# A change to a kernel

A Trainium2 kernel in raw Bass. Each change is traced through the code before it is run; then its result is given, and at the end why.

## The inputs

From the reference program:

~~~python
D_MODEL = 1024
BATCH = 1
SEQ = 512
DEPTH = 1
DEC_BATCH = 8
DEC_SEQ = 1
PAST_LEN = 4096
PAGE_SIZE = 128
W_CONF = D_MODEL // 2
CONF_K = 31
POOL_WINDOWS = (2, 4, 8, 16)
N_POOL_GROUPS = 4
W_POOL = D_MODEL // 2
POOL_GW = W_POOL // N_POOL_GROUPS
POOL_OUT_GW = D_MODEL // N_POOL_GROUPS
POOL_BUF = 15
W_SC = D_MODEL // 2
SC_K = 3
N_BRANCH = 3
SPLIT_SIZES = (W_CONF, W_CONF, W_POOL, W_SC, W_SC, W_SC, D_MODEL, D_MODEL, D_MODEL)
D_IN = 2 * W_CONF + W_POOL + 3 * W_SC + N_BRANCH * D_MODEL
N_GROUPS = 4
EXP_PER_GROUP = 4
N_EXPERTS = N_GROUPS * EXP_PER_GROUP
TOP_K_INNER = 2
D_FF_EXPERT = D_MODEL // 2
EPS = 1e-6
kernel_name = "hybrid_conv_pool_shortconv_hmoe_step"
~~~

The reference program's inputs, by name, type and shape:

~~~text
x_prompt: float32 [1, 512, 1024]
x_sample: float32 [8, 1, 1024]
state_conf: float32 [1, 8, 30, 512]
state_pool: float32 [1, 8, 15, 512]
state_sconv: float32 [1, 8, 2, 512]
c_prompt: float32 [1, 1024]
c_sample: float32 [8, 1024]
w_ada: float32 [1, 1024, 6144]
b_ada: float32 [1, 6144]
norm1_g: float32 [1, 1024]
norm2_g: float32 [1, 1024]
final_g: float32 [1024]
w_in: float32 [1, 1024, 6144]
conf_dw: float32 [1, 31, 512]
conf_dw_b: float32 [1, 512]
conf_ln_g: float32 [1, 512]
conf_ln_b: float32 [1, 512]
conf_pw: float32 [1, 512, 1024]
pool_w: float32 [1, 4, 128, 256]
pool_scale: float32 [1, 1024]
sc_dw: float32 [1, 3, 512]
sc_out: float32 [1, 512, 1024]
w_o: float32 [1, 1024, 1024]
router_g: float32 [1, 1024, 4]
router_g_b: float32 [1, 4]
router_e: float32 [1, 1024, 16]
router_e_b: float32 [1, 16]
exp_w1: float32 [1, 16, 1024, 512]
exp_w3: float32 [1, 16, 1024, 512]
exp_w2: float32 [1, 16, 512, 1024]
~~~

## The kernel

This version passes the check below. Parts that the changes do not touch are left out, as marked.

~~~python
from contextlib import ExitStack
import numpy as np
import concourse.bass as bass
from concourse import mybir
ALU = mybir.AluOpType
ACT = mybir.ActivationFunctionType
AX = mybir.AxisListType
F32 = mybir.dt.float32
F32R = mybir.dt.float32r
BF16 = mybir.dt.bfloat16
I32 = mybir.dt.int32
P = 128
D = 1024
KD = D // P
NP = 512
ND = 8
NT = NP + ND
HT = NT // 2
NTILE = NP // P + 1
W = D // 2
KW = W // P
# ... lines 22 to 27 left out
EG = 4
NE = NG * EG
FF = D // 2
KF = FF // P
EPS = 1e-6
COLS = 512
G_ADA = 6 * D // COLS
G_IN = DIN // COLS
RAW = 6
SPLIT = 4
QUARTER = 1024
TURN = 12
G_NAT = 2
G_HEAD = 4
G_GAP = 2
ITEMS = [("a", g) for g in range(G_NAT, G_HEAD)] + [("z", 0), ("z", 1)]
for _g in range(G_ADA - G_GAP - G_HEAD):
    ITEMS += [("a", G_HEAD + _g), ("z", 2 + _g)]
ITEMS += [("z", _g) for _g in range(2 + G_ADA - G_GAP - G_HEAD, G_IN)]
A_AT = {g: ITEMS.index(("a", g)) for g in range(G_NAT, G_ADA - G_GAP)}
Z_AT = [ITEMS.index(("z", g)) for g in range(G_IN)]
N_HEAD = 4 * (G_HEAD - G_NAT)
N_MIX = 4 * len(ITEMS)
N_APART = 2
C_LO = 32
N_WO = N_MIX + 9
N_EXP = N_WO + 8
MAX_TILES = NE + 2 * NT // P
LISTED = MAX_TILES + 1
# ... lines 57 to 63 stand in the diff
R_BIAS = 41
N_PARAM = 45
def trunk_step(nc, x_prompt, x_sample, state_conf, state_pool, state_sconv, c_prompt, c_sample, w_ada,
               b_ada, norm1_g, norm2_g, final_g, w_in, conf_dw, conf_dw_b, conf_ln_g, conf_ln_b, conf_pw,
               pool_w, pool_scale, sc_dw, sc_out, w_o, router_g, router_g_b, router_e, router_e_b, exp_w1,
               exp_w3, exp_w2, y_prompt, y_sample, conf_p, conf_s, pool_p, pool_s, sconv_p, sconv_s):
    mod_dram = nc.dram_tensor("mod_rows", [ND + 1, 3 * D], F32, kind="Internal").ap()
    h2_dram = nc.dram_tensor("h2_rows", [NT, D], F32, kind="Internal").ap()
    y_dram = nc.dram_tensor("expert_rows", [MAX_TILES * P, D], F32, kind="Internal").ap()
    ctx = ExitStack()
    with ctx:
        def sb(name, shape, dt=F32):
            return ctx.enter_context(nc.sbuf_tensor(name, shape, dt))
        def sem(name):
            return ctx.enter_context(nc.semaphore(name))
        raw = sb("raw", [P, RAW, QUARTER])
        w_hi = sb("w_hi", [P, SPLIT, QUARTER], F32R)
        w_lo = sb("w_lo", [P, SPLIT, QUARTER], F32R)
        hT_hi = sb("hT_hi", [P, KD, NT], F32R)
        hT_lo = sb("hT_lo", [P, KD, NT], F32R)
        region_a = sb("region_a", [P, 3 * KD * NT])
        region_b = sb("region_b", [P, 13500])
        pT = sb("pT", [P, KW, N_PARAM])
        confT = sb("confT", [P, KW, ND, CK - 1])
        poolT = sb("poolT", [P, KW, ND, PB])
        sconvT = sb("sconvT", [P, KW, ND, SK - 1])
        cT = sb("cT", [P, KD, C_LO + 16], F32R)
        fold = sb("fold", [C_LO + 16, ND + 1])
        scaleT = sb("scaleT", [P, KD, ND + 1])
        shiftT = sb("shiftT", [P, KD, ND + 1])
        ident = sb("ident", [P, P])
        ones_w = sb("ones_w", [P, P])
        before = sb("before", [P, P], BF16)
        ones16 = sb("ones16", [P, P], BF16)
        sums = sb("sums", [P, 4, 2 * NTILE])
# ... lines 99 to 116 left out
        ps = ctx.enter_context(nc.psum_tensor("ps", [P, 8, 512], F32))
# ... lines 118 to 160 left out
        gates = carve(region_a, 0, 3 * KD, NT)
        x1 = carve(region_a, 0, NTILE, D)
        bvec = carve(region_a, 5120, 5, D)
        G2, FG, G1, SH2, SC2 = range(5)
# ... lines 165 to 168 left out
        xnT = carve(region_b, 4280, KD, NP)
        nat_place = [region_b[:, at:at + QUARTER] for at in (2048, 3072, 8376, 9400, 10424, 11448, 12472)]
        nat_place.append(region_a[:, 9728:9728 + QUARTER])
        UA, UB, UC = CK - 1 + NT, PB + NT, SK - 1 + NT
        ua = carve(region_b, 0, KW, UA)
        va = carve(region_b, 2200, KW, NT)
        ub = carve(region_b, 4280, KW, UB)
        pooled = carve(region_b, 6420, KW, NT)
        uc = carve(region_b, 8500, KW, UC)
        sbr = carve(region_b, 10588, KW, NT)
        squares = carve(region_b, 0, KW, NT)
        rstdT = carve(region_b, 4280, NT)
# ... lines 181 to 184 left out
        sq_row = carve(region_b, 4096, D)
# ... lines 186 to 191 left out
        g2_dec = carve(region_b, 11264, D)
        late_raw = [raw[:, (N_EXP - N_APART + c) % RAW, :] for c in range(6)]
        yg = [[carve(region_b, at + D * n, D) for n in range(2)] for at in (9216, 0, 5120)] + [late_raw[0:2], late_raw[2:4]]
# ... lines 195 to 199 left out
        g2_rows = g2_dec[0:ND + 1, :]
# ... lines 201 to 204 left out
        tmp_a = sb("tmp_a", [P, UB])
        tmp_b = sb("tmp_b", [P, UB])
        sig = pooled[:, 2:4, :]
        rcount = sb("rcount", [P, 16])
        begun = carve(tmp_a, 0, CHOICES, LISTED + 1)
        in_tile = carve(tmp_a, 260, CHOICES * LISTED // 2).bitcast(BF16).rearrange("p (c m) -> p c m", m=LISTED)
        tile_parts = carve(tmp_b, 0, CHOICES * LISTED).bitcast(BF16).rearrange("p (c a m) -> p c a m", a=2, m=LISTED)
        tile_start = carve(tmp_b, 260, LISTED + 1)
# ... lines 213 to 254 left out
        ssq_ready = sem("ssq_ready")
        root_ready = sem("root_ready")
        ms_ready = sem("ms_ready")
# ... lines 258 to 265 left out
        conv_ready = sem("conv_ready")
# ... lines 267 to 315 left out
        rows_summed = sem("rows_summed")
# ... lines 317 to 328 left out
        x2_ready = sem("x2_ready")
        out_ready = sem("out_ready")
# ... lines 331 to 359 left out
        last_row, is_last, share_part, slot_e = (carve(region_b, route_at[0] - 2 * NTILE * (NE - 1 - n), 2, NTILE) for n in range(4))
# ... lines 361 to 363 left out
        def rows(i):
            return P if i < NP // P else ND
        def halves(m):
            return ps[:, 2 * m:2 * m + 2, 0:HT]
        def split(ap):
            return ap.rearrange("p (h t) -> p h t", h=2)
# ... lines 370 to 394 left out
        def _(sp):
# ... lines 396 to 413 left out
            for i in range(NP // P):
# ... lines 415 to 417 left out
            for n in range(N_MIX):
# ... lines 419 to 421 left out
                elif n == N_HEAD + RAW:
                    sp.wait_ge(ssq_ready, NTILE)
# ... lines 424 to 443 left out
            for b, w in enumerate((sc_out, conf_pw)):
# ... lines 445 to 508 left out
            up_weights(8, exp_w1, expert_of(slice(1, 2)), None)
# ... lines 510 to 518 left out
            for n, i in enumerate(END_ORDER):
                sp.wait_ge(out_ready, n + 1)
                dst = y_prompt[0, i * P:(i + 1) * P, :] if i < NP // P else y_sample.rearrange("b t d -> (b t) d")
                sp.dma_start(dst, x1[0:rows(i), i, :]).then_inc(out_stored, 16)
        @block.tensor
        def _(pe):
# ... lines 525 to 539 left out
            def ada_quarter(n, bank):
# ... lines 541 to 543 left out
                for k in range(2):
                    kk = 2 * q + k
                    pe.matmul(ps[0:C_LO + 16, bank, :], cT[:, kk, :], hi[:, k, :], start=(kk == 0), stop=False)
                    m = pe.matmul(ps[0:C_LO + 16, bank, :], cT[:, kk, :], lo[:, k, :], start=False, stop=(kk == KD - 1))
                m.then_inc(quarter_used, 1)
            def turn_x(k, bank):
                for i in range(NP // P):
                    t = pe.transpose(ps[:, bank, i * P:(i + 1) * P], x_in[:, i, k * P:(k + 1) * P], ident[:, :])
                t.then_inc(xT_done, 1)
            def turn_params():
                pe.wait_ge(ld_rows, 16 * len(row_loads))
                for c in range(KW):
                    cs = slice(c * P, (c + 1) * P)
# ... lines 557 to 584 left out
            def turn_mod(g, bank, at):
# ... lines 586 to 589 left out
                for k in range(4):
                    o = at + 9 * k
                    part = mod[:, (4 * g + k) * P:(4 * g + k + 1) * P]
                    if g < G_NAT:
                        t = pe.transpose(ps[:, bank, o:o + 9], part[0:ND + 1, :], ident[0:ND + 1, 0:ND + 1])
                    else:
                        t = pe.matmul(ps[:, bank, o:o + 9], part, fold[:, :], start=True, stop=True)
# ... lines 597 to 624 left out
            def z_quarter(g, q):
# ... lines 626 to 628 left out
                for m in range(4):
                    ms = slice(m * P, (m + 1) * P)
# ... lines 631 to 638 left out
                    for k in range(2):
# ... lines 640 to 643 left out
                        for w, x, start, stop in ((hi, hT_hi, first, False), (hi, hT_lo, False, False), (lo, hT_hi, False, final)):
                            for h in range(2):
                                mm = pe.matmul(ps[:, 2 * m + h, 0:HT], w[:, k, ms], x[:, kk, h * HT:(h + 1) * HT], start=start, stop=stop)
                    if q == 3 and m < 3:
                        mm.then_inc(z_done, 1)
                mm.then_inc(quarter_used, 1)
            for i in range(G_HEAD - G_NAT, len(ITEMS)):
                kind, g = ITEMS[i]
                if kind == "a":
                    pe.wait_ge(set_free[2], 1 + sum(at < i for at in Z_AT))
                    if g - G_HEAD < 3:
                        turn_states(g - G_HEAD)
                for q in range(4):
                    if kind == "a":
                        ada_quarter(4 * i + q, 4)
                    else:
                        z_quarter(g, q)
            unit = [0]
            def next_set():
                s = unit[0] % 4
                pe.wait_ge(set_free[s], 1 + G_IN + unit[0] // 4)
                unit[0] += 1
                return s
            def product(s, lhs, rhs, n):
                for k in range(n):
                    for h in range(2):
                        mm = pe.matmul(ps[:, 2 * s + h, 0:HT], lhs(k), rhs(k)[:, h * HT:(h + 1) * HT], start=(k == 0), stop=(k == n - 1))
                return mm.then_inc(mix_done, 1)
            def raw_weights(n, k):
# ... lines 673 to 680 stand in the diff
                t = pe.transpose(ps[0:23, 2 * s + 1, c * P:(c + 1) * P], ub[:, c, UB - 23:UB], ident[:, :])
            t.then_inc(mix_done, 1)
            s = next_set()
            pe.wait_ge(branch_c, KW)
            for c in range(KW):
                t = pe.transpose(ps[0:10, 2 * s, c * P:(c + 1) * P], uc[:, c, UC - 10:UC], ident[:, :])
            t.then_inc(mix_done, 1)
            pe.wait_ge(branch_b, len(WINDOWS))
            w = raw_weights(N_MIX, 4)
            for j in range(KD):
                g = j // 2
                product(next_set(), lambda k: w[:, g, (j % 2) * P:(j % 2 + 1) * P], lambda k: pooled[:, g, :], 1)
            pe.wait_ge(sq_ready, 1)
            product(next_set(), lambda k: ones_w[:, :], lambda k: squares[:, k, :], KW)
            for t in range(2 * KD):
                n = N_MIX + 1 + t // 2
                if t == 0:
                    pe.wait_ge(sbr_lo_done, KW)
                if t % 2 == 0:
                    pe.wait_ge(lo_done, splits(n))
                s = next_set()
                w_h, w_l = split_weights(n, KW)
                for k in range(KW):
                    kk = k + (KW if t < KD else 0)
                    if t == KD:
                        pe.wait_ge(va_lo_done, k + 1)
                    for w, x, start, stop in ((w_h, hT_hi, k == 0, False), (w_h, hT_lo, False, False), (w_l, hT_hi, False, k == KW - 1)):
                        for h in range(2):
                            mm = pe.matmul(ps[:, 2 * s + h, 0:HT], w[:, k, (t % 2) * P:(t % 2 + 1) * P], x[:, kk, h * HT:(h + 1) * HT], start=start, stop=stop)
                mm.then_inc(unit_done(12 + t)[0], 1)
            def w_o_part(out, i, q, k, w):
                n = rows(i)
# ... lines 713 to 716 left out
            for q in range(4):
                pe.wait_ge(lo_done, splits(N_WO + q))
                for k in range(2):
# ... lines 720 to 723 left out
                    for i in range(NTILE):
                        mm = w_o_part(ps[0:rows(i), i, :], i, q, k, split_weights(N_WO + q, 2))
                mm.then_inc(quarter_used, 1)
            def w_o_tile(i):
                if i >= 2:
                    pe.wait_ge(t_ready, i - 1)
                for q in range(4):
                    pe.wait_ge(lo_done, splits(N_WO + 4 + q))
                    for k in range(2):
                        mm = w_o_part(ps[0:rows(i), 5 + i % 2, :], i, q, k, split_weights(N_WO + 4 + q, 2))
# ... lines 734 to 737 left out
            def router_turn(i):
                n = rows(i)
# ... lines 740 to 745 left out
            def router_logits(i):
                n = rows(i)
# ... lines 748 to 780 left out
            for i in range(NTILE):
                for j in range(i + 1):
                    n = rows(j)
                    pe.matmul(ps[:, 7, i * NE:(i + 1) * NE], (before if j == i else ones16)[0:n, :], oh[0:n, j, :], start=(j == 0), stop=(j == i))
            for j in range(NTILE):
                n = rows(j)
# ... lines 787 to 790 left out
            for t in range(NTILE):
                n = rows(t)
# ... lines 793 to 800 left out
            def list_tokens():
                pe.wait_ge(tokens_marked, 3)
                for c in range(CHOICES):
                    n = rows(c % NTILE)
                    t = pe.matmul(ps[:, 7, 0:2 * LISTED], in_row[0:n, c, :], tile_parts[0:n, c, :, :].rearrange("p a m -> p (a m)"), start=(c == 0), stop=(c == CHOICES - 1))
                t.then_inc(tokens_found, 1)
            def up(c, j, bank, x=(xgT_hi, xgT_lo), quarters=range(4)):
                for q in quarters:
# ... lines 809 to 811 left out
                    for k in range(2):
                        kk = 2 * q + k
                        mm = three(ps[:, bank, :], (x[0][:, kk, :], x[1][:, kk, :]), (hi[:, k, :], lo[:, k, :]), kk == 0, kk == KD - 1)
                    mm.then_inc(quarter_used, 1)
            def down(c, j):
                for q in range(KF):
# ... lines 818 to 820 left out
                    for h in range(2):
                        hs = slice(h * COLS, (h + 1) * COLS)
# ... lines 823 to 875 left out
            def turn_shares(i):
                n = rows(i)
                out = ps[:, 0, i * P:(i + 1) * P] if i < NP // P else ps[:, 2, 0:P]
# ... lines 879 to 889 left out
            for p, (i, bank) in enumerate(zip(END_ORDER, END_BANK)):
                n = rows(i)
                if p == 4:
                    pe.wait_ge(x2_ready, 1)
                if i not in END_EARLY:
                    pe.wait_ge(pair_ready[i - 1], 32)
                    pe.wait_ge(diag_ready, 2 * i)
                    for k in range(2):
                        for h in range(2):
                            pe.matmul(ps[0:n, bank + h, :], diag[0:n, 2 * (i - 1) + k, 0:n], yg[i][k][0:n, h * COLS:(h + 1) * COLS], start=(k == 0), stop=False)
                for h in range(2):
                    if i == 0:
                        pe.wait_ge(y_out_done, last + 2 + h)
                    mm = pe.matmul(ps[:, bank + h, :], from_last[:, i * P:(i + 1) * P], y_t[:, h * COLS:(h + 1) * COLS], start=(i in END_EARLY), stop=True)
                mm.then_inc(rows_summed, 1)
        @block.scalar
        def _(act):
            steps = [0]
            def link(ins):
                steps[0] += 1
                ins.then_inc(act_step, 1)
                act.wait_ge(act_step, steps[0])
# ... lines 912 to 924 left out
            act.activation(sums[:, 2, NTILE:NTILE + 1], sums[:, 1, NTILE:NTILE + 1], ACT.Sqrt).then_inc(act_warm, 1)
# ... lines 926 to 929 left out
            for n, i in enumerate((4, 0, 1, 2, 3)):
                act.wait_ge(x_landed[i], 16)
                if n:
                    act.wait_ge(ssq_ready, n)
                act.activation(square_junk[0:rows(i), :], x_in[0:rows(i), i, :], ACT.Square, accum_out=sums[0:rows(i), 0, i:i + 1]).then_inc(ssq_ready, 1)
            act.wait_ge(ms_ready, 1)
            act.activation(sums[:, 2, 0:NTILE], sums[:, 1, 0:NTILE], ACT.Sqrt).then_inc(root_ready, 1)
# ... lines 937 to 939 left out
            def input_sampled(half):
                act.wait_ge(scaleT_ready, half + 1)
                act.wait_ge(hT_raw, half + 1)
                ks = slice(4 * half, 4 * half + 4)
                act.activation(hT_hi[:, ks, NP:NT], dec_in[:, ks, :], ACT.Copy).then_inc(hT_hi_done, 1)
            def input_prompt(k):
                act.activation(hT_hi[:, k, 0:NP], xnT[:, k, :], ACT.Identity, bias=shiftT[:, k, ND:ND + 1], scale=scaleT[:, k, ND:ND + 1]).then_inc(hT_hi_done, 1)
# ... lines 947 to 982 left out
            for i in range(G_HEAD - G_NAT, len(ITEMS)):
# ... lines 984 to 988 left out
                for m in range(4):
# ... lines 990 to 992 left out
                    if g == 0:
                        act.activation(split(ua[:, m, CK - 1:UA]), halves(m), ACT.Copy).then_inc(set_free[m], 1)
                    elif g == 1:
                        if m >= 2:
                            act.wait_ge(z_dve, m - 1)
                        act.activation(split(sig[:, m % 2, :]), halves(m), ACT.Sigmoid).then_inc(set_free[m], 1)
                    elif g == 2:
                        act.activation(split(ub[:, m, PB:UB]), halves(m), ACT.Copy).then_inc(set_free[m], 1)
                    elif g == 3:
                        act.activation(split(uc[:, m, SK - 1:UC]), halves(m), ACT.Copy).then_inc(set_free[m], 1)
                    elif g == 4:
                        act.activation(split(sbr[:, m, :]), halves(m), ACT.Copy).then_inc(set_free[m], 1)
                    else:
                        act.activation(split(gates[:, 4 * (g - 6) + m, :]), halves(m), ACT.Sigmoid).then_inc(set_free[m], 1)
# ... lines 1007 to 1020 left out
            for n, (own, last, new_p, new_s) in enumerate(((CK - 1, CK - 2, conf_p, conf_s), (PB, PB - 1, pool_p, pool_s), (SK - 1, SK - 2, sconv_p, sconv_s))):
# ... lines 1022 to 1025 left out
            for c in range(KW):
                s = act.activation(squares[:, c, :], va[:, c, :], ACT.Square)
# ... lines 1028 to 1030 left out
            act.wait_ge(ms_ready, 2)
            act.activation(tmp_b[:, 0:NT], tmp_a[:, 0:NT], ACT.Sqrt).then_inc(root_ready, 1)
            for c in range(KW + 1):
                if c < KW:
                    act.wait_ge(normed, c + 1)
                    act.activation(va[:, c, :], va[:, c, :], ACT.Silu, bias=pT[:, c, R_LB:R_LB + 1], scale=pT[:, c, R_LG:R_LG + 1]).then_inc(branch_a, 1)
                if c:
                    act.wait_ge(branch_a, c)
                    act.activation(hT_hi[:, c - 1, :], va[:, c - 1, :], ACT.Copy).then_inc(va_hi_done, 1)
            for q in range(5, 9):
                hi(N_MIX + q)
            for p, j in enumerate(MERGE_ORDER):
# ... lines 1043 to 1051 left out
            for n, dst in enumerate((G1, SH2, SC2)):
                act.dma_start(bvec[:, dst, :], mod_dram[ND, n * D:(n + 1) * D].partition_broadcast(P)).then_inc(ld_bcast, 16)
            act.dma_start(n2b, norm2_g[0].partition_broadcast(P)).then_inc(ld_bcast, 16)
            act.dma_start(bvec[:, FG, :], final_g.partition_broadcast(P)).then_inc(ld_bcast, 16)
            act.wait_ge(out_stored, 16 * 9)
            for n, dst in enumerate((g1_dec, sh2_dec, sc2_dec)):
                act.dma_start(dst[0:ND, :], mod_dram[0:ND, n * D:(n + 1) * D]).then_inc(ld_dec, 16)
            for i in range(NP // P):
                act.dma_start(x1[:, i, :], x_prompt[0, i * P:(i + 1) * P, :]).then_inc(ld_x, 16)
            act.dma_start(x1[0:ND, 4, :], x_sample.rearrange("b t d -> (b t) d")).then_inc(ld_x, 16)
# ... lines 1062 to 1066 left out
            def squares_of(i):
                n = rows(i)
                act.wait_ge(x1_ready, i + 1)
                act.activation(sq_row[0:n, :], x1[0:n, i, :], ACT.Square, accum_out=sums[0:n, 0, i:i + 1]).then_inc(ssq_ready, 1)
            def root_of(i):
                n = rows(i)
                act.wait_ge(ms_ready, 3 + i)
                act.activation(sums[0:n, 2, i:i + 1], sums[0:n, 1, i:i + 1], ACT.Sqrt).then_inc(root_ready, 1)
            def store_h2(i):
                n = rows(i)
                act.wait_ge(h2_ready, i + 1)
                act.dma_start(h2_dram[i * P:i * P + n, :], h2[i % 3][0:n, :]).then_inc(h2_stored[i % 3], 16)
            def turned_h2(i):
                n = rows(i)
# ... lines 1081 to 1083 left out
                for half, bank in ((0, i), (1, 7)):
                    out = act.activation(h2T[:, 4 * half:4 * half + 4, 0:n],
                                         ps[:, bank, :].rearrange("p (k t) -> p k t", k=4)[:, :, 0:n], ACT.Copy)
# ... lines 1087 to 1111 left out
            def y_out(jm, used):
                act.wait_ge(quarter_used, used)
                act.wait_ge(y_stored, jm * 16 + 1)
                act.activation(split(y_t), ps[:, 4:6, :], ACT.Copy).then_inc(y_out_done, 1)
# ... lines 1116 to 1146 left out
                his(11, 12, j)
                y_store(j, j - 1)
                his(12, 15, j)
            his(3, 4, last)
            silu_tile(last)
            his(4, 7, last)
            y_out(before_last, TURN * last + splits(N_EXP + 3))
            his(7, 8, last)
            y_store(last, before_last)
            his(8, 11, last)
            turned_product_out(last)
            his(11, 12, last)
            act.wait_ge(from_last_done, 1)
            act.wait_ge(lo_done, TURN * last + splits(N_EXP + 5))
            act.activation(from_last[:, 0:NP], ps[:, 0, :], ACT.Copy).then_inc(from_last_ready, 1)
            act.activation(from_last[:, NP:], ps[:, 2, 0:P], ACT.Copy).then_inc(from_last_ready, 1)
            def scale_first(i):
                n = rows(i)
                act.wait_ge(yg_ready[END_EARLY.index(i)][0], 16)
                act.activation(yg[i][0][0:n, :], yg[i][0][0:n, :], ACT.Copy, scale=share_part[0:n, 0, i:i + 1]).then_inc(yg_scaled, 1)
            act.wait_ge(lo_done, TURN * last + splits(N_EXP + 4))
            act.wait_ge(slots_ready, 1)
            scale_first(0)
            for i in range(1, 4):
                for k in range(2):
                    act.activation(diag[:, 2 * (i - 1) + k, :], ident[:, :], ACT.Copy, scale=share_part[:, k, i:i + 1]).then_inc(diag_ready, 1)
            scale_first(4)
            act.wait_ge(quarter_used, TURN * last + splits(N_EXP + 11))
            act.wait_ge(y_stored, 16 * last + 1)
# ... lines 1176 to 1187 stand in the diff
            pool.memset(ident[:, :], 0.0).then_inc(pool_chain, 1)
            pool.memset(before[:, :], 1.0).then_inc(pool_chain, 1)
            pool.memset(ones_w[:, :], 1.0 / W).then_inc(pool_chain, 1)
            pool.memset(ones16[:, :], 1.0).then_inc(pool_chain, 1)
            pool.iota(tok_id[:, :], [[0, 1]], base=0, channel_multiplier=1).then_inc(pool_chain, 1)
            pool.iota(tile_no[:, :], [[1, LISTED + 1]], base=0, channel_multiplier=0).then_inc(pool_chain, 1)
            pool.iota(slot_no[:, :], [[1, P]], base=0, channel_multiplier=0).then_inc(pool_chain, 1)
            pool.wait_ge(pool_chain, 7)
            pool.affine_select(out=ident[:, :], in_=ident[:, :], compare_op=ALU.not_equal, fill=1.0, base=0,
                               pattern=[[-1, P]], channel_multiplier=1).then_inc(const_ready, 1)
            pool.affine_select(out=before[:, :], in_=before[:, :], compare_op=ALU.is_gt, fill=0.0, base=0,
                               pattern=[[1, P]], channel_multiplier=-1).then_inc(const_ready, 1)
            def branch_rest(first, branch, hi_ready, signal):
                for c in range(KW):
                    pool.wait_ge(hi_ready, c + 1)
                    pool.tensor_tensor(hT_lo[:, first + c, :], branch[:, c, :], hT_hi[:, first + c, :].bitcast(F32), ALU.subtract).then_inc(signal, 1)
            pool.wait_ge(set_free[0], 1 + 1)
            pool.memset(zeros, 0.0).then_inc(pool_chain, 1)
            pool.wait_ge(pool_chain, 8)
            for t in range(NE, MAX_TILES):
                pool.dma_start(y_dram[t * P:(t + 1) * P, :], zeros).then_inc(y_zeroed, 16)
            branch_rest(KW, sbr, sbr_hi_done, sbr_lo_done)
            branch_rest(0, va, va_hi_done, va_lo_done)
            for p in range(3):
                pool.wait_ge(h2_stored[p], 16 * ((NTILE + 2 - p) // 3))
            def gather(j):
                pool.wait_ge(slot_idx_ready, j + 1)
                pool.sem_inc(gather_free, 1)
                pool.indirect_dma_start(xg, None, h2_dram, bass.IndirectOffsetOnAxis(ap=slot_idx[:, :], axis=0)).then_inc(xg_ready, 16)
# ... lines 1217 to 1231 left out
            pool.dma_start(bvec[:, G2, :], mod_dram[ND, 0:D].partition_broadcast(P)).then_inc(gate_spread, 16)
# ... lines 1233 to 1240 left out
            for i in (0, 4, 1, 2, 3):
                n = rows(i)
# ... lines 1243 to 1245 left out
                for k in range(2):
                    ready = yg_ready[END_EARLY.index(i)][k] if i in END_EARLY else pair_ready[i - 1]
                    pool.indirect_dma_start(yg[i][k][0:n, :], None, y_dram, bass.IndirectOffsetOnAxis(ap=slot_i[0:n, k, i:i + 1], axis=0)).then_inc(ready, 16)
        @block.vector
        def _(dve):
            steps = [0]
            def link(ins, signal=None, value=0):
                if signal is None:
                    steps[0] += 1
                ins.then_inc(dve_step if signal is None else signal, 1)
                dve.wait_ge(dve_step if signal is None else signal, steps[0] if signal is None else value)
            def rsqrt(ms, root, out, tmp, n_root):
                dve.wait_ge(root_ready, n_root)
                link(dve.reciprocal(out, root))
                link(dve.tensor_tensor(tmp, out, out, ALU.mult))
                link(dve.tensor_tensor(tmp, tmp, ms, ALU.mult))
                link(dve.tensor_scalar(tmp, tmp, -0.5, 1.5, ALU.mult, ALU.add))
                link(dve.tensor_tensor(out, out, tmp, ALU.mult))
            dve.memset(sums[:, :, :], 1.0).then_inc(sums_ready, 1)
# ... lines 1265 to 1267 left out
            for t in range(NTILE):
                dve.memset(tok_parts[0:rows(t), t, 0:1], float(t))
            dve.wait_ge(const_ready, 2)
            for t in range(NTILE):
                dve.tensor_copy(tok_parts[0:rows(t), t, 1:2], tok_id[0:rows(t), 0:1])
# ... lines 1273 to 1285 left out
            def mod_group(g):
                cols = mod[:, g * COLS:(g + 1) * COLS] if g < G_HEAD else mod_rest[:, (g - G_HEAD) * COLS:(g - G_HEAD + 1) * COLS]
                dve.wait_ge(quarter_used, 4 * A_AT[g] + 4)
                if g < G_HEAD:
                    dve.tensor_copy(cols, ps[0:C_LO + 16, (4, 7)[g - G_NAT], :]).then_inc(mod_ready, 1)
                    return
                bank = 4
                link(dve.tensor_tensor(cols, ps[0:ND + 1, bank, :], cols, ALU.add))
                dve.tensor_tensor(cols, ps[C_LO:C_LO + ND + 1, bank, :], cols, ALU.add).then_inc(mod_ready, 1)
# ... lines 1295 to 1306 left out
            def mean_squares():
                dve.wait_ge(ssq_ready, NTILE)
                dve.tensor_scalar(sums[:, 1, 0:NTILE], sums[:, 0, 0:NTILE], 1.0 / D, EPS, ALU.mult, ALU.add).then_inc(ms_ready, 1)
            def norm_root():
                rsqrt(sums[:, 1, 0:NTILE], sums[:, 2, 0:NTILE], sums[:, 3, 0:NTILE], sums[:, 2, 0:NTILE], 1)
            def scale_out(half):
                dve.wait_ge(modT_done, half + 1)
                ks = slice(4 * half, 4 * half + 4)
# ... lines 1315 to 1323 left out
            def sampled_input(half):
                ks = slice(4 * half, 4 * half + 4)
                link(dve.tensor_tensor(dec_in[:, ks, :], xsT[:, ks, :], scaleT[:, ks, 0:ND], ALU.mult))
                dve.tensor_tensor(dec_in[:, ks, :], dec_in[:, ks, :], shiftT[:, ks, 0:ND], ALU.add).then_inc(hT_raw, 1)
            def sampled_rest(half):
                ks = slice(4 * half, 4 * half + 4)
                dve.wait_ge(hT_hi_done, 5 * half + 1)
                dve.wait_ge(hT_raw, half + 1)
                rest(hT_lo[:, ks, NP:NT], dec_in[:, ks, :], hT_hi[:, ks, NP:NT]).then_inc(hT_lo_done, 1)
            def prompt_sum(k):
# ... lines 1334 to 1336 left out
                dve.tensor_scalar((tmp_a, tmp_b)[k % 2][:, 0:NP], xnT[:, k, :], scaleT[:, k, ND:ND + 1], shiftT[:, k, ND:ND + 1], ALU.mult, ALU.add).then_inc(hT_sum, 1)
            def prompt_rest(k):
                dve.wait_ge(hT_sum, k + 1)
                dve.wait_ge(hT_hi_done, k + 2 + k // 4)
                rest(hT_lo[:, k, 0:NP], (tmp_a, tmp_b)[k % 2][:, 0:NP], hT_hi[:, k, 0:NP]).then_inc(hT_lo_done, 1)
            mean_squares()
            norm_root()
            for t in range(NTILE):
                dve.tensor_scalar(x_in[0:rows(t), t, :], x_in[0:rows(t), t, :], sums[0:rows(t), 3, t:t + 1], None, ALU.mult).then_inc(xn_ready, 1)
# ... lines 1346 to 1385 left out
            def taps(t):
                for c in range(KW):
                    w = pT[:, c, R_TAPS + t:R_TAPS + t + 1]
                    if t:
                        dve.wait_ge(conv_step, KW * (t - 1) + c + 1)
                        dve.scalar_tensor_tensor(va[:, c, 0:NP], ua[:, c, t:t + NP], w, va[:, c, 0:NP], ALU.mult, ALU.add).then_inc(conv_step, 1)
                    else:
                        dve.wait_ge(z_dve, c + 1)
                        dve.tensor_scalar(va[:, c, 0:NP], ua[:, c, 0:NP], w, pT[:, c, R_CB:R_CB + 1], ALU.mult, ALU.add).then_inc(conv_step, 1)
            def conv_sampled():
# ... lines 1396 to 1399 left out
                va_d, ua_d = va[:, :, NP:NT], ua[:, :, CK - 1 + NP:UA]
# ... lines 1401 to 1404 left out
                dve.tensor_tensor(va_d, va_d, pT[:, :, R_CB:R_CB + 1].broadcast_to([P, KW, ND]), ALU.add).then_inc(conv_ready, 1)
            def pooling(g):
                w = WINDOWS[g]
                dve.wait_ge(set_free[g], 1 + 3)
                src, n = ub[:, g, 0:PB + NP], 1
                for dst in (tmp_a, tmp_b, tmp_a, tmp_b)[:g + 1]:
                    at = 2 * n - 1
                    link(dve.tensor_tensor(dst[:, at:PB + NP], src[:, at:PB + NP], src[:, at - n:PB + NP - n], ALU.add))
                    src, n = dst, 2 * n
                tok, tot, out = ub[:, g, PB:PB + NP], src[:, PB:PB + NP], pooled[:, g, 0:NP]
# ... lines 1415 to 1417 left out
                tok, out, tot = ub[:, g, PB + NP:UB], pooled[:, g, NP:NT], small[:, 32:40]
# ... lines 1419 to 1421 left out
            def times_s_c():
                for m in range(4):
                    dve.wait_ge(*z_complete(5, m))
                    dve.wait_ge(set_free[m], 1 + 5)
                    dve.tensor_tensor(split(uc[:, m, SK - 1:UC]), halves(m), split(uc[:, m, SK - 1:UC]), ALU.mult).then_inc(set_free[m], 1)
            def short_conv(m):
                dve.wait_ge(set_free[m], 1 + 6)
                tap = [pT[:, m, R_STAPS + t:R_STAPS + t + 1] for t in range(SK)]
                acc = tmp_a[:, 0:NP]
                link(dve.tensor_scalar(acc, uc[:, m, 0:NP], tap[0], None, ALU.mult))
                link(dve.scalar_tensor_tensor(acc, uc[:, m, 1:1 + NP], tap[1], acc, ALU.mult, ALU.add))
                link(dve.scalar_tensor_tensor(acc, uc[:, m, 2:2 + NP], tap[2], acc, ALU.mult, ALU.add))
                link(dve.tensor_tensor(sbr[:, m, 0:NP], sbr[:, m, 0:NP], acc, ALU.mult))
                acc = tmp_a[:, 0:ND]
                link(dve.tensor_scalar(acc, sconvT[:, m, :, 0:1].rearrange("p s r -> p (s r)"), tap[0], None, ALU.mult))
                link(dve.scalar_tensor_tensor(acc, sconvT[:, m, :, 1:2].rearrange("p s r -> p (s r)"), tap[1], acc, ALU.mult, ALU.add))
                link(dve.scalar_tensor_tensor(acc, uc[:, m, SK - 1 + NP:UC], tap[2], acc, ALU.mult, ALU.add))
                link(dve.tensor_tensor(sbr[:, m, NP:NT], sbr[:, m, NP:NT], acc, ALU.mult), branch_c, m + 1)
            for n in range(N_HEAD + 6, N_MIX):
                kind, g = ITEMS[n // 4]
                q = 4 * g + n % 4 if kind == "z" else -1
                if n == 4 * Z_AT[1] + 7:
                    glu()
                elif n == 4 * Z_AT[5] + 7:
                    times_s_c()
                lo(n)
                if n % 4 == 0 and ITEMS[n // 4 - 1][0] == "a":
                    if ITEMS[n // 4 - 1][1] - G_HEAD < 3:
                        states_out(ITEMS[n // 4 - 1][1] - G_HEAD)
                    mod_group(ITEMS[n // 4 - 1][1])
                if 11 <= q < 11 + CK:
                    taps(q - 11)
                elif q == 11 + CK:
                    conv_sampled()
                elif 11 + CK < q <= 11 + CK + len(WINDOWS):
# ... lines 1457 to 1464 stand in the diff
            def unit(n):
                dve.wait_ge(*unit_done(n))
                return n % 4
            def free_at(n):
                return 1 + G_IN + n // 4 + 1
            for j in range(KD):
                s = unit(3 + j)
                dve.scalar_tensor_tensor(split(gates[:, KD + j, :]), halves(s), pT[:, j % 4, R_PS + j // 4:R_PS + j // 4 + 1], split(gates[:, KD + j, :]), ALU.mult, ALU.mult).then_inc(set_free[s], 1)
            lo(N_MIX + 1)
            s = unit(11)
            link(dve.tensor_scalar(split(tmp_b[:, 0:NT]), halves(s), EPS, None, ALU.add), set_free[s], free_at(11))
            dve.tensor_copy(tmp_a[:, 0:NT], tmp_b[:, 0:NT]).then_inc(ms_ready, 1)
            dve.wait_ge(ms_ready, 2)
            lo(N_MIX + 2)
            lo(N_MIX + 3)
            rsqrt(tmp_a[:, 0:NT], tmp_b[:, 0:NT], rstdT, tmp_b[:, 0:NT], 2)
            def merged_rest(p):
                dve.wait_ge(m_hi_done, p + 1)
                j = MERGE_ORDER[p]
                rest(hT_lo[:, j, :], gates[:, KD + j, :], hT_hi[:, j, :]).then_inc(m_lo_done, 1)
            def merge(t):
                first, j = (2 * KD, t) if t < KD else (0, MERGE_ORDER[t - KD])
                s = unit(12 + t)
                tmp = (tmp_a, tmp_b)[t % 2][:, 0:NT]
                link(dve.tensor_tensor(split(tmp), halves(s), split(gates[:, first + j, :]), ALU.mult), set_free[s], free_at(12 + t))
                dve.tensor_tensor(gates[:, KD + j, :], gates[:, KD + j, :], tmp, ALU.add).then_inc(merged, 1)
            for c in range(KW):
                if c in (0, 3):
                    merge(c // 3)
                dve.tensor_tensor(va[:, c, :], va[:, c, :], rstdT, ALU.mult).then_inc(normed, 1)
# ... lines 1495 to 1514 left out
            link(dve.scalar_tensor_tensor(bvec[:, SC2, :], bvec[:, SC2, :], 1.0, n2b, ALU.add, ALU.mult))
# ... lines 1516 to 1522 left out
            def row_means(i, col, n_ssq, n_root):
                n = rows(i)
                dve.wait_ge(ssq_ready, n_ssq)
                link(dve.tensor_scalar(sums[0:n, 1, col:col + 1], sums[0:n, 0, col:col + 1], 1.0 / D, EPS, ALU.mult, ALU.add), ms_ready, n_root)
            def row_rsqrt(i, col, n_root):
                n = rows(i)
                ms, root, out = (sums[0:n, r, col:col + 1] for r in (1, 2, 3))
                dve.wait_ge(root_ready, n_root)
                link(dve.reciprocal(out, root))
                link(dve.scalar_tensor_tensor(root, out, ms, out, ALU.mult, ALU.mult))
                link(dve.tensor_scalar(root, root, -0.5, 1.5, ALU.mult, ALU.add))
                link(dve.tensor_tensor(out, out, root, ALU.mult))
                return out
            def logit_tile(i):
                n = rows(i)
                dve.wait_ge(logit_done, i + 1)
                dve.tensor_tensor(logits[0:n, i, :], ps[0:n, i, 0:NR], rbias[0:n, :], ALU.add).then_inc(logits_ready, 1)
            def residual(i):
                n = rows(i)
                dve.wait_ge(*((wo_done, i + 1) if i < NTILE - 1 else (quarter_used, splits(N_WO + 7))))
                g1 = bvec[0:n, G1, :] if i < NP // P else g1_dec[0:ND, :]
                dve.tensor_tensor(t_row[0:n, 0:COLS], ps[0:n, i, :], g1[:, 0:COLS], ALU.mult)
                link(dve.tensor_tensor(t_row[0:n, COLS:D], ps[0:n, 5 + i % 2, :], g1[:, COLS:D], ALU.mult), t_ready, i + 1)
                link(dve.tensor_tensor(x1[0:n, i, :], x1[0:n, i, :], t_row[0:n, :], ALU.add), x1_ready, i + 1)
            def second_norm(i):
                n = rows(i)
                r = row_rsqrt(i, i, 3 + i)
# ... lines 1550 to 1552 left out
                sc2 = bvec[0:n, SC2, :] if i < NP // P else sc2_dec[0:ND, :]
                link(dve.scalar_tensor_tensor(h2[i % 3][0:n, :], x1[0:n, i, :], r, sc2, ALU.mult, ALU.mult))
                shift = bvec[0:n, SH2, :] if i < NP // P else sh2_dec[0:ND, :]
                dve.tensor_tensor(h2[i % 3][0:n, :], h2[i % 3][0:n, :], shift, ALU.add).then_inc(h2_ready, 1)
            for i in range(NTILE + 1):
# ... lines 1558 to 1561 left out
                if i < NTILE:
                    row_means(i, i, NTILE + i + 1, 3 + i)
# ... lines 1564 to 1617 left out
            for full in range(2, (NT + P - 1) // P):
# ... lines 1619 to 1651 left out
            for k in range(2):
                cs = slice(k * NTILE, (k + 1) * NTILE)
# ... lines 1654 to 1659 left out
            list_out(slice(1, 2))
# ... lines 1661 to 1676 left out
            list_out(slice(2, 3))
# ... lines 1678 to 1682 left out
            turned_product_rest(0)
            dve.wait_ge(exp_ready, 2)
            link(dve.tensor_reduce(col1[:, :, 3], exp_out[0], AX.X, ALU.add))
            link(dve.tensor_scalar(col1[:, :, 4], col1[:, :, 5], 1.0, None, ALU.add))
            link(dve.tensor_tensor(col1[:, :, 4], col1[:, :, 4], col1[:, :, 3], ALU.mult))
            link(dve.reciprocal(share[:, 0, :], col1[:, :, 4]))
            link(dve.tensor_tensor(share[:, 1, :], share[:, 0, :], col1[:, :, 5], ALU.mult), share_ready, 1)
            los(12, 15)
            link(dve.tensor_scalar(last_base, ends[:, NE - 1:NE], float(P), -float(P), ALU.mult, ALU.add))
            link(dve.tensor_scalar(last_row, slot_f, last_base, None, ALU.subtract))
            link(dve.tensor_scalar(is_last, last_row, 0.0, None, ALU.is_ge))
            link(dve.tensor_tensor(share_part, share, is_last, ALU.mult))
            for n in range(2):
                dve.tensor_tensor(slot_e[:, n, :], slot_f[:, 1 - n, :], slot_f[:, n, :], ALU.subtract)
            link(dve.tensor_tensor(share_part, share, share_part, ALU.subtract))
            link(dve.tensor_tensor(slot_e, slot_e, is_last, ALU.mult))
            dve.tensor_tensor(slot_i[:, :, :], slot_e, slot_f, ALU.add).then_inc(slots_ready, 1)
            with dve.Fori(1, last) as j:
                los(3, 7, j)
                product_tile(j, TURN * j + splits(N_EXP + 3))
                los(7, 8, j)
                turned_rows_rest(j + 1)
                list_out(bass.ds(j + 2, 1))
                los(8, 11, j)
                turned_product_rest(j)
                los(11, 15, j)
            los(3, 10, last)
            product_tile(last, TURN * last + splits(N_EXP + 7))
            los(10, 11, last)
# ... lines 1712 to 1742 stand in the diff
        'exp_w1', 'exp_w3', 'exp_w2']
_OUTS = [(1, NP, D), (ND, 1, D), (1, 1, CK - 1, W), (1, ND, CK - 1, W), (1, 1, PB, W), (1, ND, PB, W),
         (1, 1, SK - 1, W), (1, ND, SK - 1, W)]
def kernel(**inputs):
    import concourse.bacc as bacc
    from concourse.bass_utils import run_bass_kernel_spmd
    nc = bacc.Bacc("TRN2", target_bir_lowering=False, num_devices=1)
    arrays, args = {}, []
    for name in _INS:
        a = np.ascontiguousarray(inputs[name])
        arrays[f"in_{name}_dram"] = a
        args.append(nc.dram_tensor(f"in_{name}_dram", a.shape, mybir.dt.from_np(a.dtype), kind="ExternalInput").ap())
    for i, shape in enumerate(_OUTS):
        args.append(nc.dram_tensor(f"out_{i}_dram", shape, F32, kind="ExternalOutput").ap())
    trunk_step(nc, *args)
    r = run_bass_kernel_spmd(nc, [arrays], core_ids=[0])
    return tuple(r.results[0][f"out_{i}_dram"] for i in range(len(_OUTS)))
~~~

## The check

Each version is built for the chip and then run in the instruction-level simulator with its race detector on. The run must end, and the outputs must be finite and agree with the reference within bounds. A version can fail by a data race, a semaphore race, a deadlock, NaN or inf, wrong values, a read of memory that it has not written, or a refusal by the build. The simulator fills memory that was never written with NaN and refuses most reads of bytes that still belong to an earlier tile.

## Change 1, to the kernel above

~~~diff
--- before.py
+++ after.py
@@ -57,7 +57,7 @@
 CHOICES = 2 * NTILE
 NR = NG + NE
 END_EARLY = (0, 4)
-END_ORDER = (0, 1, 4, 2, 3)
+END_ORDER = (0, 4, 1, 2, 3)
 END_BANK = (6, 2, 0, 4, 6)
 MERGE_ORDER = (4, 5, 6, 7, 0, 1, 2, 3)
 R_TAPS, R_STAPS, R_CB, R_LG, R_LB, R_N1, R_PS = 0, 31, 34, 35, 36, 37, 39
@@ -673,8 +673,8 @@
                 place, ready, count = raw_place(n)
                 pe.wait_ge(ready, count)
                 return place.rearrange("p (k n) -> p k n", k=k)
-            pe.wait_ge(conv_ready, 1)
-            product(next_set(), lambda k: ones_w[:, :], lambda k: va[:, k, :], KW)
+            pe.wait_ge(conv_ready, 2)
+            product(next_set(), lambda k: ones_w[:, :], lambda k: tmp_b[:, 0:NT], 1)
             s = next_set()
             for c in range(KW):
                 pe.transpose(ps[0:38, 2 * s, c * P:(c + 1) * P], ua[:, c, UA - 38:UA], ident[:, :])
@@ -1176,12 +1176,22 @@
             for h in range(2):
                 act.activation(y_t[:, h * COLS:(h + 1) * COLS], ps[:, 4 + h, :], ACT.Copy).then_inc(y_out_done, 1)
             act.activation(sums[:, 2, 0:1], sums[:, 1, 0:1], ACT.Sqrt)
-            for p, t in enumerate(END_ORDER):
+            def end_square(p):
+                t = END_ORDER[p]
                 n = rows(t)
                 act.wait_ge(x2_ready, p + 1)
                 act.activation(sq_row[0:n, :], x1[0:n, t, :], ACT.Square, accum_out=sums[0:n, 0, NTILE + t:NTILE + t + 1]).then_inc(ssq_ready, 1)
-                act.wait_ge(ms_ready, 3 + NTILE + p)
-                act.activation(sums[0:n, 2, NTILE + t:NTILE + t + 1], sums[0:n, 1, NTILE + t:NTILE + t + 1], ACT.Sqrt).then_inc(root_ready, 1)
+            def end_root(p):
+                t = END_ORDER[p]
+                act.wait_ge(ms_ready, 2 + NTILE + p)
+                act.activation(sums[:, 2, NTILE + t:NTILE + t + 1], sums[:, 1, NTILE + t:NTILE + t + 1], ACT.Sqrt).then_inc(root_ready, 1)
+            end_square(0)
+            end_square(1)
+            act.wait_ge(ms_ready, 3 + NTILE)
+            act.activation(sums[:, 2, NTILE:2 * NTILE:4], sums[:, 1, NTILE:2 * NTILE:4], ACT.Sqrt).then_inc(root_ready, 1)
+            for p in range(2, NTILE):
+                end_square(p)
+                end_root(p)
             act.wait_ge(out_stored, 16 * (3 + 6 + NTILE))
         @block.gpsimd
         def _(pool):
@@ -1457,8 +1467,11 @@
                     pooling(q - 12 - CK)
                 if q >= 44:
                     short_conv(q - 44)
+            dve.wait_ge(conv_ready, 1)
+            dve.tensor_tensor(tmp_b[:, 0:NT], va[:, 0, :], va[:, 1, :], ALU.add)
+            link(dve.tensor_tensor(tmp_a[:, 0:NT], va[:, 2, :], va[:, 3, :], ALU.add))
+            dve.tensor_tensor(tmp_b[:, 0:NT], tmp_b[:, 0:NT], tmp_a[:, 0:NT], ALU.add).then_inc(conv_ready, 1)
             dve.wait_ge(mix_done, 1)
-            dve.wait_ge(conv_ready, 1)
             for c in range(KW):
                 s = dve.tensor_tensor(split(va[:, c, :]), split(va[:, c, :]), halves(0), ALU.subtract)
                 s.then_inc(centred if c < KW - 1 else set_free[0], 1)
@@ -1712,31 +1725,63 @@
             turned_product_rest(last)
             los(11, 12, last)
             dve.wait_ge(gate_spread, 16)
-            for e, i in enumerate(END_EARLY):
-                n = rows(i)
+            def early_sum(i):
+                e, n = END_EARLY.index(i), rows(i)
                 dve.wait_ge(yg_scaled, e + 1)
                 dve.wait_ge(yg_ready[e][1], 16)
                 y = yg[i][1][0:n, :]
+                link(dve.scalar_tensor_tensor(y, y, share_part[0:n, 1, i:i + 1], yg[i][0][0:n, :], ALU.mult, ALU.add))
+            def add_rows(i):
+                p, n = END_ORDER.index(i), rows(i)
+                bank = END_BANK[p]
                 g2 = bvec[0:n, G2, :] if i < NP // P else g2_dec[0:ND, :]
-                link(dve.scalar_tensor_tensor(y, y, share_part[0:n, 1, i:i + 1], yg[i][0][0:n, :], ALU.mult, ALU.add))
-                link(dve.tensor_tensor(y, y, g2, ALU.mult))
-                link(dve.tensor_tensor(x1[0:n, i, :], x1[0:n, i, :], y, ALU.add))
-            for p in range(NTILE + 2):
-                if p < NTILE:
-                    i, bank = END_ORDER[p], END_BANK[p]
-                    n = rows(i)
-                    y = yg[i][0][0:n, :]
-                    dve.wait_ge(rows_summed, p + 1)
-                    g2 = bvec[0:n, G2, :] if i < NP // P else g2_dec[0:ND, :]
+                dve.wait_ge(rows_summed, p + 1)
+                y = yg[i][0][0:n, :]
+                if i == 4:
+                    link(dve.tensor_tensor(split(y), ps[0:n, bank:bank + 2, :], split(yg[i][1][0:n, :]), ALU.add))
+                    link(dve.tensor_tensor(y, y, g2, ALU.mult))
+                else:
                     link(dve.tensor_tensor(split(y), ps[0:n, bank:bank + 2, :], split(g2), ALU.mult))
-                    dve.tensor_tensor(x1[0:n, i, :], x1[0:n, i, :], y, ALU.add).then_inc(x2_ready, 1)
-                if 1 <= p <= NTILE:
-                    i = END_ORDER[p - 1]
-                    row_means(i, NTILE + i, 2 * NTILE + p, 2 + NTILE + p)
-                if p >= 2:
-                    t = END_ORDER[p - 2]
-                    r = row_rsqrt(t, NTILE + t, 3 + NTILE + p - 2)
-                    dve.scalar_tensor_tensor(x1[0:rows(t), t, :], x1[0:rows(t), t, :], r, bvec[0:rows(t), FG, :], ALU.mult, ALU.mult).then_inc(out_ready, 1)
+                dve.tensor_tensor(x1[0:n, i, :], x1[0:n, i, :], y, ALU.add).then_inc(x2_ready, 1)
+            def root_inverse(cols, n_root):
+                ms, root, out = (sums[:, r, cols] for r in (1, 2, 3))
+                dve.wait_ge(root_ready, n_root)
+                link(dve.reciprocal(out, root))
+                link(dve.tensor_tensor(root, out, ms, ALU.mult))
+                link(dve.tensor_tensor(root, root, out, ALU.mult))
+                link(dve.tensor_scalar(root, root, -0.5, 1.5, ALU.mult, ALU.add))
+                link(dve.tensor_tensor(out, out, root, ALU.mult))
+            def scaled_out(t):
+                r = sums[0:rows(t), 3, NTILE + t:NTILE + t + 1]
+                dve.scalar_tensor_tensor(x1[0:rows(t), t, :], x1[0:rows(t), t, :], r, bvec[0:rows(t), FG, :], ALU.mult, ALU.mult).then_inc(out_ready, 1)
+            def end_means(p):
+                t = END_ORDER[p]
+                row_means(t, NTILE + t, 2 * NTILE + p + 1, 2 + NTILE + p)
+            def finished(p):
+                t = END_ORDER[p]
+                row_rsqrt(t, NTILE + t, 2 + NTILE + p)
+                scaled_out(t)
+            early_sum(0)
+            link(dve.tensor_tensor(yg[0][1], yg[0][1], bvec[:, G2, :], ALU.mult))
+            link(dve.tensor_tensor(x1[:, 0, :], x1[:, 0, :], yg[0][1], ALU.add))
+            early_sum(4)
+            add_rows(0)
+            add_rows(4)
+            add_rows(1)
+            both = slice(NTILE, 2 * NTILE, 4)
+            dve.wait_ge(ssq_ready, 2 * NTILE + 2)
+            link(dve.tensor_scalar(sums[:, 1, both], sums[:, 0, both], 1.0 / D, EPS, ALU.mult, ALU.add), ms_ready, 3 + NTILE)
+            root_inverse(both, 3 + NTILE)
+            scaled_out(0)
+            end_means(2)
+            scaled_out(4)
+            add_rows(2)
+            finished(2)
+            end_means(3)
+            add_rows(3)
+            finished(3)
+            end_means(4)
+            finished(4)
 _INS = ['x_prompt', 'x_sample', 'state_conf', 'state_pool', 'state_sconv', 'c_prompt', 'c_sample', 'w_ada', 'b_ada',
         'norm1_g', 'norm2_g', 'final_g', 'w_in', 'conf_dw', 'conf_dw_b', 'conf_ln_g', 'conf_ln_b', 'conf_pw',
         'pool_w', 'pool_scale', 'sc_dw', 'sc_out', 'w_o', 'router_g', 'router_g_b', 'router_e', 'router_e_b',
~~~

### Trace

1. The diff, hunk by hunk.
- `END_ORDER` becomes (0, 4, 1, 2, 3). `END_BANK` is unchanged, so tile 4 takes banks 2-3 and tile 1 banks 0-1.
- PE: the first mix product waits `conv_ready` 2 and multiplies `tmp_b[:, 0:NT]` once, in place of four `va` chunks.
- ACT tail: squares for positions 0 and 1 back to back, one Sqrt on columns 5 and 9, then square and root pairs for positions 2 to 4.
- DVE after the z loop: three adds into `tmp_b` and `tmp_a`, and a second `conv_ready` increment.
- DVE tail: rewritten with `early_sum`, `add_rows`, `root_inverse`, `scaled_out`, `end_means`, `finished`. It touches `yg`, `x1`, `sums`, `x2_ready`, `ssq_ready`, `ms_ready`, `root_ready` and `out_ready`.

2. PE banks under the new order: p=0 tile 0 in 6-7, p=1 tile 4 in 2-3, p=2 tile 1 in 0-1, p=3 tile 2 in 4-5, p=4 tile 3 in 6-7. Can tile 4 overwrite bank 2 while ACT copies `ps[:, 2, 0:P]` to `from_last`? Tile 0, still first, waits `y_out_done, last + 2 + h`. ACT issues both `from_last` copies before the `y_t` copies that raise it, and its queue is strict FIFO. The wait on `from_last_ready` lies in lines 879-889, which are left out. The old order already put tile 1 into bank 2 at p=1. Banks 4-5 at p=3 follow the same `y_out_done` waits. Bank 6 at p=4 waits `x2_ready, 1`, which comes after DVE's linked PSUM read of tile 0.

3. PE counts: `rows_summed` rises to p+1, and `add_rows` takes p from `END_ORDER.index(i)`, giving 1 for tile 0, 2 for tile 4 and 3 for tile 1. The Pool gather order 0, 4, 1, 2, 3 is unchanged. SP stores in `END_ORDER`, and `out_ready` rises for 0, 4, then `finished(2..4)` = tiles 1, 2, 3. These agree.

4. The convolution mean: do the adds read complete `va`? `dve.wait_ge(conv_ready, 1)` is the condition under which PE used to read `va`; the waits inside `conv_sampled` are partly left out. The `tmp_b` add has no link, but the following `tmp_a` add is linked on the same FIFO queue, so its completion covers both before the third add. Earlier use of `tmp_a` by `short_conv` ends with `link(..., branch_c, m + 1)`; `pooling` use of `tmp_b` precedes the last of those linked operations.

5. Does `conv_ready` 2 deadlock? DVE reaches the adds after n = N_MIX-1. Its loop waits on `set_free`, `quarter_used` and weight splits, all produced before PE's mix section; printed lines show nothing in the loop waiting on `mix_done`. PE gets 2 and raises `mix_done` to 1, and DVE then subtracts. The next printed write of `tmp_b` is at `unit(11)`, after that. The rhs is [128, 520] F32, cut into halves of 260; UB is 535, so it fits. The sum of four chunks times 1/W is the same mean.

6. Tail counts. Before the tail `ssq_ready` is 10 and `ms_ready` and `root_ready` are 7. DVE waits `ssq_ready` 12 (positions 0 and 1), raises `ms_ready` to 8; ACT waits 3+5=8, raises `root_ready` to 8; `root_inverse(both, 8)` matches. Position 2: ssq 13, ms 9, root 9. Position 4: ssq 15, ms 11, root 11. ACT's square for position 2 needs `x2_ready` 3, and `add_rows(1)` is issued before the ssq 12 wait. For positions 3 and 4 `add_rows` also precedes `end_means`. No cycle appears.

7. Columns and values: slice(5, 10, 4) gives 5 and 9, tiles 0 and 4. Rows 8-127 of column 9 were set by `dve.memset(sums[:, :, :], 1.0)`, so the full-height Sqrt reads finite data. Tile 4 computes (PSUM + `yg[4][1]`) times g2, and tile 0 adds its early part separately; both equal the old sums. `split(yg[i][1][0:n, :])` and the bank pair are both [8, 2, 512], with one PSUM operand.

8. `x1` ordering: `scaled_out(0)` and `scaled_out(4)` write `x1` after ssq 12, hence after ACT's squares and the adds behind them. For tiles 1 to 3, `root_ready` is raised after the square. `yg[i][0]` as scratch follows `rows_summed`, after PE's last read.

9. `sq_row` remains. Every end square writes `sq_row[0:n, :]`, region_b 4096 to 5119. In the old loop each Square was followed by `act.wait_ge(ms_ready, ...)`, which DVE raised only after waiting on that square's `ssq_ready`, so two writes of `sq_row` never met. What orders the first two now? Between them ACT has only `act.wait_ge(x2_ready, 2)`.

10. Follow that wait. `x2_ready` reaches 2 at `add_rows(4)`. DVE issues `add_rows(0)` then `add_rows(4)`; in between it waits on `rows_summed` and its own links, never on `ssq_ready`. PE's `rows_summed` 2 does not depend on ACT's square either; its `x2_ready, 1` wait is at p=4. So no semaphore carries completion of square 0 to the start of square 1, yet rows 0-7 of all 1024 `sq_row` columns are written by both.

11. Does queue order close it? ACT is strict FIFO, but that is issue order; the ScalarE timings say back-to-back ACTIVATEs overlap by about 93 ns, and the Trainium skill does not grant completion of one before the next begins. The kernel's opening squares face the same scratch reuse and put `if n: act.wait_ge(ssq_ready, n)` before each new write of `square_junk`, although inputs and accumulator columns differ. That wait has no other visible purpose than this write after write. The end has no counterpart for positions 0 and 1.

12. The next pairs are safe: square 2 follows ACT's wait on `ms_ready` 8, raised after ssq 12, and squares 3 and 4 follow the `ms_ready` waits of `end_root`. The accumulator columns 5 and 9 are disjoint, so results would stay right; the fault is an unordered overwrite of junk.

13. Weighing: counts, banks and values agree and no deadlock is visible. The one fault found is the write after write on `sq_row` between `end_square(0)` and `end_square(1)`, which no semaphore orders on any schedule. The forecast is a data race report there; the doubt is whether the detector accepts same-queue order for two writes of one engine.

Verdict before the run: it fails with a data race (chance of passing: 35 in 100).

### Result

The version failed with a data race.

~~~text
RaceCondition: Single-core race (core 0)
WRITE(region_b) without proper synchronization with prior op WRITE(region_b) which is Activation instruction #579, but this WRITE is only synchronized with Activation instructions through #577.
Prior Instruction I-5851 : ACT Activation wait:S[x2_ready]>=1 out=[dt.float32@region_b_set+4096:[[13500, 128], [1, 1024]], dt.float32@sums_set+5:[[40, 128], [1, 1]]] in=[dt.float32@region_a_set:[[12480, 128], [1, 1024]], 0, 1, 0] func=ActivationFunctionType.Square  update:S[ssq_ready]++1
Current Instruction I-5853 : ACT Activation wait:S[x2_ready]>=2 out=[dt.float32@region_b_set+4096:[[13500, 8], [1, 1024]], dt.float32@sums_set+9:[[40, 8], [1, 1]]] in=[dt.float32@region_a_set+4096:[[12480, 8], [1, 1024]], 0, 1, 0] func=ActivationFunctionType.Square  update:S[ssq_ready]++1
~~~

## Trying a fix

Steps 9 to 11 found this. I-5851 is `end_square(0)`, with 128 rows at region_b+4096; I-5853 is `end_square(1)`, 8 rows there. Its `x2_ready` 2 leaves Activation #579 uncovered. A repair needs `ssq_ready` 11 between them: ten earlier increments plus square 0.

~~~diff
--- before.py
+++ after.py
@@ -1187,4 +1187,5 @@
                 act.activation(sums[:, 2, NTILE + t:NTILE + t + 1], sums[:, 1, NTILE + t:NTILE + t + 1], ACT.Sqrt).then_inc(root_ready, 1)
             end_square(0)
+            act.wait_ge(ssq_ready, 2 * NTILE + 1)
             end_square(1)
             act.wait_ge(ms_ready, 3 + NTILE)
~~~

`ssq_ready` stands at 10 before the tail, so 11 means that square 0 has completed, and its own increment satisfies the wait without DVE. Squares 2 to 4 already follow `ms_ready` 8, 9 and 10, each raised after the preceding square. No count or space changes. The remaining risk is a later fault in the rewritten tail that the race hid; the strided columns 5 and 9 and the `x1` order look sound. Chance of passing: 90 in 100.

The patched version passed the check.

The run confirms that `ssq_ready` 11 between the squares closes the race, and that no further fault showed in the tail; the patched version was not run on a chip. The patch cures the fault. It gives up any overlap of square 0 with square 1, while the shared Sqrt for columns 5 and 9 and the new tile order remain. The wait is one repair and not the only one: a scratch row of its own for one of the two squares would also remove the overlapping write. The convolution hunk passed only as part of the whole.

## Why change 1 failed

The rule comes from the message: with no explicit drain between them, a write over a write by two ACT instructions needs a semaphore path from the completion of the first, or of a later ACT compute instruction, and issue order in the queue does not supply it. The old loop had one: after each Square ACT waited on `ms_ready`, which `row_means` raised only after that square's `ssq_ready`.

On a chip the overwritten bytes are scratch that no printed line reads afterwards, and the accumulator columns 5 and 9 differ, so the outputs would not change; only the checker objects (not run).

The trace in hindsight. The cause named is the real one, and steps 9 to 11 decided it. The counts recompute: `ms_ready` 7 before the tail and 8 for the pair, and `ssq_ready` 12 once both squares are done. The result settles step 13's doubt: the detector does not accept same-queue order for two ACT writes. Step 2 left `from_last_ready` to unseen lines, and step 5's claim about the z loop covers printed lines only; the patched version keeps that code and ran to its end in the simulator. No second fault showed.

To carry over. When ACT's per-item loop is split so that two items run before the reply wait, check every shared scratch output, discarded ones included, for a semaphore path to the second write from the completion of the first, or of a later compute instruction in the same queue, or for an explicit drain between the two.
